# A change to a kernel

A Trainium2 kernel in raw Bass. Each change is traced through the code before it is run; then its result is given, and at the end why.

## The inputs

From the reference program:

~~~python
D_MODEL = 1024
BATCH = 1
SEQ = 1024
DEPTH = 1
DEC_BATCH = 8
DEC_SEQ = 8
PAST_LEN = 8192
PAGE_SIZE = 128
RW_HEAD = 64
RW_HEADS = D_MODEL // 128
RW_DIM = RW_HEADS * RW_HEAD
RW_DECAY_LORA = 64
RW_A_LORA = 64
RW_GATE_LORA = 128
RW_LN_EPS = 64e-5
RW_COLS = 3 * RW_DIM + RW_DECAY_LORA + RW_A_LORA + RW_GATE_LORA
SSM_DIM = D_MODEL
SSM_HEAD = 64
SSM_HEADS = SSM_DIM // SSM_HEAD
SSM_GROUPS = 2
SSM_STATE = 128
SSM_CONV = 4
SSM_CHUNK = 128
SSM_CONV_DIM = SSM_DIM + 2 * SSM_GROUPS * SSM_STATE
SSM_COLS = SSM_DIM + SSM_CONV_DIM + SSM_HEADS
GATE_COLS = 2 * D_MODEL
IN_COLS = RW_COLS + SSM_COLS + GATE_COLS
PEER_HEADS = 8
PEER_NKEYS = 128
PEER_EXPERTS = PEER_NKEYS * PEER_NKEYS
PEER_TOPK = 16
PEER_DKEY = 256
PEER_BLOCK = 128
NORM_EPS = 1e-6
kernel_name = 'rwkv7_mamba2_peer_hybrid_step'
~~~

The reference program's inputs, by name, type and shape:

~~~text
x_prompt: float32 [1, 1024, 1024]
x_sample: float32 [8, 8, 1024]
c_prompt: float32 [1, 1024]
c_sample: float32 [8, 1024]
state_shift: float32 [1, 8, 1024]
state_wkv: float32 [1, 8, 8, 64, 64]
state_conv: float32 [1, 8, 3, 1536]
state_ssm: float32 [1, 8, 16, 64, 128]
w_ada: float32 [1, 1024, 6144]
b_ada: float32 [1, 6144]
norm1_g: float32 [1, 1024]
w_in: float32 [1, 1024, 6416]
rw_mu: float32 [1, 1792]
rw_w0: float32 [1, 512]
rw_w2: float32 [1, 64, 512]
rw_a0: float32 [1, 512]
rw_a2: float32 [1, 64, 512]
rw_g2: float32 [1, 128, 512]
rw_k_k: float32 [1, 512]
rw_k_a: float32 [1, 512]
rw_r_k: float32 [1, 8, 64]
rw_ln_w: float32 [1, 512]
rw_ln_b: float32 [1, 512]
ssm_conv_w: float32 [1, 4, 1536]
ssm_conv_b: float32 [1, 1536]
ssm_dt_bias: float32 [1, 16]
ssm_A_log: float32 [1, 16]
ssm_D: float32 [1, 16]
ssm_norm_w: float32 [1, 1024]
w_pa: float32 [1, 512, 1024]
w_pb: float32 [1, 1024, 1024]
w_out: float32 [1, 1024, 1024]
norm2_g: float32 [1, 1024]
peer_wq: float32 [1, 1024, 2048]
peer_keys: float32 [1, 8, 2, 128, 128]
peer_u: float32 [1, 16384, 1024]
peer_v: float32 [1, 16384, 1024]
final_g: float32 [1024]
w_ada_f: float32 [1024, 2048]
b_ada_f: float32 [2048]
~~~

## The kernel

This version passes the check below. Parts that the changes do not touch are left out, as marked.

~~~python
from contextlib import ExitStack
import numpy as np
import concourse.bass as bass
from concourse import mybir
F32 = mybir.dt.float32
F32R = mybir.dt.float32r
I32 = mybir.dt.int32
U32 = mybir.dt.uint32
ALU = mybir.AluOpType
ACT = mybir.ActivationFunctionType
AX = mybir.AxisListType
P = 128
D = 1024
KC = D // P
SEQ = 1024
NSEQ, DSEQ = 8, 8
T = SEQ + NSEQ * DSEQ
TX = 1 + SEQ + NSEQ * (DSEQ + 1)
TXE = TX + TX % 2
NCOND = 1 + NSEQ
RH, RD = 8, 64
RDIM = RH * RD
NPAIR = RDIM // P
SH, SD, SG, SN = 16, 64, 2, 128
# ... lines 25 to 31 left out
CL = 64
NCH = SEQ // CL
SL = 128
# ... lines 35 to 40 left out
PCOLS = {}
_at = 0
for _name, _n in (("b_ada", 64), ("norm1_g", 8), ("norm2_g", 8), ("final_g", 8), ("mu_lora", 2),
                  ("conv_w", 48), ("conv_b", 12), ("ssm_norm_w", 8), ("ln_w", 4), ("ln_b", 4)):
    PCOLS[_name] = slice(_at, _at + _n)
    _at += _n
NPAR = _at
RWP_MU, RWP_W0, RWP_A0, RWP_KK, RWP_KA, RWP_RK = 0, 3, 4, 5, 6, 7
SH1, SC1, GT1, SH2, SC2, GT2, SHF, SCF = (8 * i for i in range(8))
ROW = 4 * P + D
ROW_V = 2 * P
ROW_RUNS = ((0, ROW_V + D), (P, ROW_V + D), (ROW_V, ROW_V + D + P), (ROW_V, ROW))
# ... lines 53 to 58 stand in the diff
    def __init__(self, sem, *steps, lead=1):
        self.sem, self.steps, self.n, self.lead = sem, list(steps), len(steps), lead
        assert len(set(steps)) == len(steps), steps
        self.next = 0
    def inc(self, step):
        assert self.steps[self.next % self.n] == step, (self.steps[self.next % self.n], step)
        self.next += 1
        return self.sem, 1
    def done(self, step, rounds=0):
        return rounds * self.n + self.steps.index(step) + 1
    def credit(self, eng):
        eng.sem_inc(self.sem, self.n * self.lead)
    def now(self, step, r):
        return r * self.n + (self.n * self.lead + self.steps.index(step) + 1)
    def before(self, step, r):
        return self.earlier(step, 1, r)
    def earlier(self, step, m, r):
# ... lines 76 to 81 stand in the diff
    return ap.rearrange("p a b -> p (a b)")
def banked(ps):
    return flat(ps[:, :, :])[:, BANKED_AT:BANKED_AT + T]
class Core:
    def __init__(self, nc, ctx, io):
        self.nc, self.ctx, self.io, self.sems, self.old = nc, ctx, io, [], []
    def sem(self, name):
        self.sems.append(self.nc.alloc_semaphore(name=name))
        return self.sems[-1]
# ... lines 91 to 94 left out
        self.nc.clear_and_free_semaphores(self.old)
        self.old = []
    def twin(self, name, shape, at=None):
        if at is None:
            at = self.nc.sbuf_base - 4 * int(np.prod(shape[1:]))
# ... lines 100 to 107 stand in the diff
    return k.nc.vector.scalar_tensor_tensor(out=k.mod[:, at:at + 8, :], in0=k.mod[:, at:at + 8, :], scalar=1.0,
                                            in1=bc(k.par[:, PCOLS[g]].unsqueeze(2), [P, 8, NCOND]),
                                            op0=ALU.add, op1=ALU.mult)
def phase_start(k, pj, low_at):
# ... lines 112 to 114 left out
    with ExitStack() as ctx:
        sb = lambda n, s, dt=F32: ctx.enter_context(nc.sbuf_tensor(n, s, dt))
        cT = k.cT
        ce = sb("ce", [P, KC, NCOND])
# ... lines 119 to 122 left out
        sq = nc.alloc_sbuf_tensor_at("norm1_sq", [P, 2, T], dtype=F32, offset=low_at)
        total = nc.alloc_sbuf_tensor_at("norm1_sq_sum", [P, T], dtype=F32, offset=low_at + 8 * T)
        rstd = sb("norm1_rstd", [P, T])
        ps = [ctx.enter_context(nc.psum_tensor(f"ada_ps{i}", [P, 512], F32)) for i in range(2)]
# ... lines 127 to 137 left out
        s_silu = k.sem("cond_silu_step")
# ... lines 139 to 144 left out
        s_sq = k.sem("norm1_square_done")
        s_add = k.sem("norm1_square_added")
        s_sum = k.sem("norm1_summed")
        s_r = k.sem("norm1_rstd_step")
# ... lines 149 to 155 left out
        with nc.Block() as block:
# ... lines 157 to 176 left out
            def _(act):
                act.wait_ge(s_c, 16)
                nc.scalar.activation(ce[:, :, :], cT[:, :, :], ACT.Exp, scale=-1.0).then_inc(s_exp, 1)
# ... lines 180 to 206 left out
            def _(pool):
# ... lines 208 to 214 left out
                nc.gpsimd.affine_select(out=k.ident[:, :], in_=k.ident[:, :], compare_op=ALU.not_equal, fill=1.0,
                                        base=0, pattern=[[-1, P]], channel_multiplier=1).then_inc(s_const, 1)
# ... lines 217 to 325 left out
CONV_IN = PADP + SEQ + NSEQ * (PADP + DSEQ)
# ... lines 327 to 335 left out
        self.whole, self.size, self.at = whole, size, 0
# ... lines 337 to 345 left out
class Projection:
    def __init__(self, k, ctx, xh, xl):
        nc = k.nc
        self.k, self.xh, self.xl = k, xh, xl
        sb = lambda n, s, dt=F32: ctx.enter_context(nc.sbuf_tensor(n, s, dt))
# ... lines 351 to 355 left out
        self.ps = ctx.enter_context(nc.psum_tensor("in_ps", [P, 5, 512], F32))
# ... lines 357 to 378 left out
        def at(part):
            a, b = EXT_CHUNKS[part]
            return self.ps[0:cols, 4, 256 * parity:256 * parity + b - a] if part == 2 else self.ps[0:cols, 2 * parity + part, 0:b - a]
# ... lines 382 to 443 left out
def phase_inputs(k, pj):
    nc, io = k.nc, k.io
    with ExitStack() as ctx:
        keep = ctx.enter_context(nc.sbuf_tensor("pre_keep", [P, T], F32))
        rp = ctx.enter_context(nc.sbuf_tensor("rwp_rp", [P, NPAIR * 8], F32))
        lw = ctx.enter_context(nc.sbuf_tensor("rwp_lw", [P, NPAIR, 2, P], F32))
        SIZE = 3 * TX + 13 * T
        arena = ctx.enter_context(nc.sbuf_tensor("pre_arena", [P, SIZE], F32))
        c_ = Slices(arena, SIZE)
        e, acc, sg = ([c_.take(P, CONV_IN) for i in range(2)] for n in range(3))
# ... lines 454 to 456 left out
        dx = c_.take(SH, TX)
        dkeep, dtx, ex, sq, poly = (c_.take(SH, T) for n in range(5))
        rec = dx[:, 0:T]
        rows = c_.take(SH, 3, T)
# ... lines 461 to 464 left out
        linv, lprev, cs, kk, rn, t1, kp, gate = (r_.take(P, T) for n in range(8))
        sw, a, lam = (x[:, i, 0:T] for i in range(3))
        bonus = cs
# ... lines 468 to 483 left out
        cw, cb = k.par[:, PCOLS["conv_w"]], k.par[:, PCOLS["conv_b"]]
# ... lines 485 to 490 left out
        PE = Progress(k.sem("rwp_pe"), "gate", "zw", "za", "norm", "bonus")
        AC = Progress(k.sem("rwp_act"), "gate", "sw", "a", "lam", "linv", "lprev", "ln", "rn")
        DV = Progress(k.sem("rwp_dve"), "sub", "mix", "kkr", "sq", "cs", "csx", "norm_floor", "am", "kp", "kk",
                      "b", "rk", "ends", "outs", "bonus")
# ... lines 495 to 505 left out
                        sp.wait_ge(CD.sem, CD.now("silu", m - 2))
# ... lines 507 to 568 left out
                def product(lhsT, rhs, step):
                    for a0, b0 in TOK_CHUNKS_BANKED:
                        mm = nc.tensor.matmul(pa[:, a0:b0], lhsT, rhs[:, a0:b0], start=True, stop=True)
                    mm.then_inc(*PE.inc(step))
# ... lines 573 to 577 left out
                            pe.wait_ge(DV.sem, DV.before("bonus", r))
                            product(lw[:, r, 1, :], lora[:, 1, :], "gate")
                        elif j == 1:
                            pe.wait_ge(AC.sem, AC.now("gate", r))
# ... lines 582 to 587 left out
                            pe.wait_ge(DV.sem, DV.now("sq", r))
# ... lines 589 to 619 left out
                        act.wait_ge(CD.sem, CD.before("silu", 2 * r))
# ... lines 621 to 629 left out
                        act.wait_ge(CD.sem, CD.now("silu", m))
# ... lines 631 to 655 left out
                    act.wait_ge(DV.sem, DV.before("bonus", r))
# ... lines 657 to 662 left out
                    act.wait_ge(PE.sem, PE.now("gate", r))
# ... lines 664 to 680 left out
                    act.wait_ge(AC.sem, AC.now("ln", r))
                    ac.activation(rn, rn, ACT.Exp, scale=-0.5).then_inc(*AC.inc("rn"))
                    evac(4)
                    act.wait_ge(AC.sem, AC.now("gate", r))
# ... lines 685 to 690 left out
                    act.wait_ge(DV.sem, DV.now("bonus", r))
# ... lines 692 to 742 left out
                        dve.wait_ge(CA.sem, CA.now("sigmoid", m))
                        s_ = sg[h][:, 0:CONV_OUT]
                        v.tensor_tensor(s_, a_, s_, ALU.mult).then_inc(*CD.inc("silu"))
# ... lines 746 to 764 left out
                    v.tensor_tensor(rn, kk, kk, ALU.mult).then_inc(*DV.inc("sq"))
# ... lines 766 to 769 left out
                    dve.wait_ge(PE.sem, PE.now("norm", r))
# ... lines 771 to 793 left out
                    dve.wait_ge(PE.sem, PE.now("bonus", r))
                    v.tensor_tensor(bonus, pa[:, 0:T], q[:, 2, :], ALU.mult).then_inc(*DV.inc("bonus"))
def halves():
    return slice(0, 64), slice(64, 128)
# ... lines 798 to 810 left out
    for rows in halves():
# ... lines 812 to 848 left out
    def __init__(self, k, ctx, tag, h, other=None):
        sb = lambda n, s: ctx.enter_context(k.nc.sbuf_tensor(f"{tag}_{n}{h}", s, F32))
# ... lines 851 to 858 left out
    nc, PE, AC, DV, h = k.nc, b.PE, b.AC, b.DV, ch.h
    ps = b.ps
    heads = [(p_, rows) for p_ in range(NPAIR) for rows in halves()]
# ... lines 862 to 867 left out
    for p_, rows in heads:
# ... lines 869 to 874 left out
    for p_, rows in heads:
        mm = nc.tensor.matmul(four(BANK_M)[rows, p_, :], in5[rows, KA, p_, :], in5[rows, BT, p_, :], start=True, stop=True)
# ... lines 877 to 880 left out
        for p_, rows in heads:
# ... lines 882 to 890 left out
        for p_, rows in heads:
# ... lines 892 to 895 left out
        for p_, rows in heads:
# ... lines 897 to 902 left out
    nc, PE, AC, h = k.nc, b.PE, b.AC, ch.h
# ... lines 904 to 913 left out
    v, PE, DV, h = k.nc.vector, b.PE, b.DV, ch.h
# ... lines 915 to 940 left out
        part = lambda ap: ap[:, :, needed]
# ... lines 942 to 950 left out
    def __init__(self, k, ctx, tag, levels, chunks, after_pe, after_act, after_dve, sets=1):
        sb = lambda n, s: ctx.enter_context(k.nc.sbuf_tensor(f"{tag}_{n}", s, F32))
# ... lines 953 to 956 left out
        self.ps = ctx.enter_context(k.nc.psum_tensor(f"{tag}_ps", [P, 8, 512], F32))
        each = lambda steps: [f"{s}_{h}" for h in chunks for s in steps]
        self.PE = Progress(k.sem(f"{tag}_pe"), *in_turn_steps(chunks, ["mt", "m", "tok"], [["mx"], ["xmx"]], levels), *each(after_pe))
        self.AC = Progress(k.sem(f"{tag}_act"), *in_turn_steps(chunks, ["tok"], [["mx"]], levels), *each(after_act))
        self.DV = Progress(k.sem(f"{tag}_dve"), *inverse_steps(chunks, levels), *each(after_dve))
class RwSampleBuffers:
    def __init__(self, k, ctx, b, chunk, levels):
        self.chunk, self.ps, self.rhs, self.u = chunk, b.ps, b.rhs, b.u
        after = lambda *steps: [f"{s}_0" for s in steps]
        self.PE = Progress(k.sem("rws_pe"), *in_turn_steps((0,), ["mt", "m", "tok"], [["mx"], ["xmx"]], levels),
                           *after("rhs", "u", "y", "s"))
        self.AC = Progress(k.sem("rws_act"), *in_turn_steps((0,), ["tok"], [["mx"]], levels), *after("u", "y"))
        self.DV = Progress(k.sem("rws_dve"), *inverse_steps((0,), levels),
                           *after("rhs", "umask", "s_add", "s"))
# ... lines 971 to 976 left out
        self.k, self.in5, self.S = k, right("in", [P, 5, NPAIR, CL]), right("state", [P, NSEQ, NPAIR, CL])
# ... lines 978 to 986 left out
        self.inx = [right(f"in{i}", [P, NXBC, SL]) for i in range(3)]
        self.rows = [right(f"rows{i}", [SH, 3, SL]) for i in range(2)]
        self.csb = [csb0, right("cs_all1", [P, SH, SL])]
# ... lines 990 to 996 left out
        rows = self.k.io["ssd_rows"]
# ... lines 998 to 1001 left out
        for q, part in enumerate(halves()):
            eng.dma_start(self.d[part, :], bc(self.k.io["ssm_D"][q:q + 1, :], [64, KC])).then_inc(self.k.s_d, 16)
def phase_rw_prompt(k, rws, ssd):
    nc, io = k.nc, k.io
    BANK_Y, BANK_S, BANK_MOD = 0, 1, 2
    with ExitStack() as ctx:
        b = RwBuffers(k, ctx, "rwc", LEVELS, (0, 1), [], [], [], sets=2)
        PE, AC, DV = b.PE, b.AC, b.DV
# ... lines 1010 to 1013 left out
        sb = lambda n, s: ctx.enter_context(nc.sbuf_tensor(f"rwc_{n}", s, F32))
        in5 = [k.first_chunk] + [sb(f"in{i}", [P, 5, NPAIR, CL]) for i in range(1, 4)]
        S = sb("state", [P, NPAIR, CL])
# ... lines 1017 to 1029 left out
        heads = [(p_, rows) for p_ in range(NPAIR) for rows in halves()]
# ... lines 1031 to 1048 left out
        with nc.Block() as block:
# ... lines 1050 to 1266 left out
            def _(dve):
# ... lines 1268 to 1294 left out
                def sample_inputs_masked():
                    dve.wait_ge(rws.s_in, 32)
                    n = 2 * NPAIR // KR_PIECES
                    src = rws.in5[:, 0:2, :, :].rearrange("p q a t -> p (q a) t").unsqueeze(2)
# ... lines 1299 to 1332 left out
def phase_ssd_prompt(k, ssd, smp, ob, d, z):
    nc, io = k.nc, k.io
    with ExitStack() as ctx:
        sb = lambda n, s: ctx.enter_context(nc.sbuf_tensor(f"sp_{n}", s, F32))
        two = lambda n, s: [sb(f"{n}{i}", s) for i in range(2)]
        inx, rows, csb, s_x, s_in = ssd.inx, ssd.rows, ssd.csb, ssd.s_x, ssd.s_in
        col = two("col", [P, 3, SH])
        cb = two("cb", [P, SG, SL])
        btok = two("btok", [P, SG, SN])
        xt = two("xt", [P, SH, SD])
        xd = two("xd", [P, SH, SD])
        w = two("w", [P, SH, SL])
        ce = two("ce", [P, SH, SL])
        end = two("end", [P, SH])
        S = sb("state", [P, SH, SD])
        ps = ctx.enter_context(nc.psum_tensor("sp_ps", [P, 8, 512], F32))
        cview = ps[:, 0, 0:3 * SH].rearrange("p (q h) -> p q h", q=3)
        bcv = ps[:, 1, :].rearrange("p (i g m) -> p i g m", i=2, g=SG)
        xv = ps[:, 2:4, :].rearrange("p a b -> p (a b)").rearrange("p (h m) -> p h m", h=SH)
        yv = ps[:, 4:6, :].rearrange("p a b -> p (a b)").rearrange("p (a l) -> p a l", a=KC)
# ... lines 1353 to 1360 left out
        with nc.Block() as block:
# ... lines 1362 to 1365 left out
                        sp.wait_ge(DB.sem, DB.done("skip", c - 3))
                    ssd.load_x(sp, c)
                    sp.wait_ge(PF.sem, PF.done("col", c - 2))
# ... lines 1369 to 1424 left out
                        act.wait_ge(DF.sem, DF.done("xd", c - 2))
                    a.activation(ce[h][:, :, :], csb[h][:, :, :], ACT.Exp).then_inc(*AF.inc("excs"))
                    act.wait_ge(PF.sem, PF.done("col", c))
                    a.activation(col[h][:, 0:2, :], cview[:, 0:2, :], ACT.Copy)
                    a.activation(col[h][:, 2, :], cview[:, 2, :], ACT.Exp).then_inc(*AF.inc("col"))
                    act.wait_ge(PF.sem, PF.done("bc", c))
                    a.activation(btok[h][:, :, :], bcv[:, 1, :, :], ACT.Copy).then_inc(*AF.inc("btok"))
                    act.wait_ge(AF.sem, AF.done("col", c))
# ... lines 1433 to 1438 left out
            def _(dve):
                v = nc.vector
                def front(c):
                    h = c % 2
                    dve.wait_ge(AF.sem, AF.done("btok", c))
                    v.tensor_tensor(cb[h][:, :, :], bcv[:, 0, :, :], bc(k.ssd_mask[:, :].unsqueeze(1), [P, SG, SL]),
                                    ALU.mult).then_inc(*DF.inc("cb"))
# ... lines 1446 to 1448 left out
                    v.tensor_tensor(xt[h][:, :, :], xv, bc(col[h][:, 0, :].unsqueeze(2), [P, SH, SD]), ALU.mult).then_inc(*DF.inc("x"))
                    dve.wait_ge(DF.sem, DF.done("x", c))
                    v.tensor_tensor(xd[h][:, :, :], xt[h][:, :, :], bc(col[h][:, 2, :].unsqueeze(2), [P, SH, SD]), ALU.mult).then_inc(*DF.inc("xd"))
                    v.tensor_copy(end[h][:, :], ce[h][:, :, SL - 1]).then_inc(*DF.inc("end"))
                    dve.wait_ge(DF.sem, DF.done("end", c))
                    for g in range(SG):
                        hh = slice(8 * g, 8 * g + 8)
                        last = v.tensor_tensor(ce[h][:, hh, :], ce[h][:, hh, :], bc(inx[c % 3][:, 10 + g:11 + g, :], [P, 8, SL]), ALU.mult)
                    last.then_inc(*DF.inc("ce"))
                    dve.wait_ge(AF.sem, AF.done("dec", c))
                    for g in range(SG):
                        hh = slice(8 * g, 8 * g + 8)
                        last = v.tensor_tensor(w[h][:, hh, :], w[h][:, hh, :], bc(cb[h][:, g:g + 1, :], [P, 8, SL]), ALU.mult)
                    last.then_inc(*DF.inc("w"))
                def back(c):
# ... lines 1464 to 1468 left out
                    last.then_inc(*DB.inc("skip"))
                    v.tensor_tensor(S[:, :, :], S[:, :, :], bc(end[h][:, :].unsqueeze(2), [P, SH, SD]), ALU.mult).then_inc(*DB.inc("decay"))
# ... lines 1471 to 1476 left out
                v.memset(S[:, :, :], 0.0).then_inc(s_S, 1)
# ... lines 1478 to 1490 left out
class SsdSampleInput:
    def __init__(self, k):
        L = NSEQ * DSEQ
        self.k = k
        self.inx, self.rows = k.lasting("ss_in", [P, NXBC, L]), k.lasting("ss_rows", [SH, 3, L])
        self.csb = k.lasting("ss_cs_all", [P, SH, L])
        self.s_in = k.sem("ss_in_loaded")
    def load(self, eng):
        io = self.k.io
        eng.dma_start(self.inx[:, :, :], io["xbc"][:, :, SEQ:T].rearrange("a p t -> p a t")).then_inc(self.s_in, 16)
        eng.dma_start(self.rows[:, :, :], io["ssd_rows"][:, :, SEQ:T]).then_inc(self.s_in, 16)
        one_row = io["ssd_rows"][:, 1:2, SEQ:T].rearrange("h o t -> o h t")
        eng.dma_start(self.csb[:, :, :], bc(one_row, [P, SH, NSEQ * DSEQ])).then_inc(self.s_in, 16)
# ... lines 1504 to 1512 left out
def rw_post_load(k, eng, p_, y, gate, bonus):
    h = p_ % 2
    eng.dma_start(y[h][:, :].rearrange("p (c t) -> p c t", t=CL),
                  k.io["rw_y"][:, :, p_, :].rearrange("c p t -> p c t")).then_inc(k.s_rw_in[h], 16)
    eng.dma_start(gate[h][:, :], k.io["rw_gate"][p_]).then_inc(k.s_rw_in[h], 16)
    eng.dma_start(bonus[h][:, :], k.io["rw_bonus"][p_]).then_inc(k.s_rw_in[h], 16)
def phase_ssd_samples_and_post(k, smp, oa, ob, d, z, mw):
# ... lines 1520 to 1525 stand in the diff
        y, gate, bonus = ([sb(f"{n}{i}", [P, T]) for i in range(2)] for n in ("y", "gate", "bonus"))
        S = sb("state", [P, NSEQ, SH, SD])
        col = sb("col", [P, 3, SH])
        cb = sb("cb", [P, SG, L])
        btok = sb("btok", [P, SG, SN])
# ... lines 1531 to 1549 stand in the diff
        s_sm = k.sem("ss_state_matmul")
        s_dec = k.sem("ss_state_decayed")
# ... lines 1552 to 1569 stand in the diff
            def _(sp):
                rw_post_load(k, sp, 0, y, gate, bonus)
                sp.dma_start(S[:, :, :, :].rearrange("p s h m -> p s (h m)"), io["ssmT"].rearrange("s n m -> n s m")).then_inc(s_S, 16)
# ... lines 1573 to 1579 stand in the diff
                    sp.dma_start(io["ssm_out"][1 + s0:3 + s0].rearrange("s n m -> n s m"),
                                 S[:, s0:s0 + 2, :, :].rearrange("p s h m -> p s (h m)")).then_inc(s_out, 16)
# ... lines 1582 to 1616 stand in the diff
                        for i, o_ in out:
                            nc.tensor.matmul(o_, xt[0:L, i, :], w[0:L, i, :], start=True, stop=False)
                        for s in range(NSEQ):
                            t = slice(DSEQ * s, DSEQ * s + DSEQ)
                            for i, o_ in out:
                                mm = nc.tensor.matmul(o_[:, t], S[:, s, i, :], ce[:, i, t], start=False, stop=s == NSEQ - 1)
                    return mm
# ... lines 1624 to 1633 left out
                for i in range(3):
                    mm = nc.tensor.matmul(cview[0:L, i, :], rows[:, i, :], k.ident[0:SH, 0:SH], start=True, stop=True)
                mm.then_inc(*PE.inc("col"))
                for g in range(SG):
                    nc.tensor.matmul(bcv[0:L, 0, g, 0:L], inx[:, 8 + g, :], inx[:, 10 + g, :], start=True, stop=True)
                    mm = nc.tensor.transpose(bcv[0:L, 1, g, :], inx[:, 8 + g, :], k.ident[:, :])
                mm.then_inc(*PE.inc("bc"))
# ... lines 1641 to 1713 stand in the diff
                a.activation(col[0:L, 0:2, :], cview[0:L, 0:2, :], ACT.Copy)
# ... lines 1715 to 1786 stand in the diff
                    for g in range(SG):
                        n = 2 * s + g
# ... lines 1789 to 1847 stand in the diff
    oa_r, ob_r, x1_r, xa_r = rounded
    as_f = lambda ap: ap.bitcast(F32)
    with ExitStack() as ctx:
        sb = lambda n, s, dt=F32: ctx.enter_context(nc.sbuf_tensor(f"mg_{n}", s, dt))
# ... lines 1852 to 1864 left out
        sq, total, tmp = [oa[:, i, :] for i in range(2)], oa[:, 2, :], oa[:, 3, :]
        ps = [ctx.enter_context(nc.psum_tensor(f"mg_ps{i}", [P, 3, 512], F32)) for i in range(2)]
# ... lines 1867 to 1878 left out
        s_sq = k.sem("mg_square_done")
        s_add = k.sem("mg_square_added")
        s_sum = k.sem("mg_squares_summed")
        s_r = k.sem("mg_rstd_step")
        s_a = k.sem("mg_scaled")
        PE = Progress(k.sem("mg_pe"), "a", "b")
        AC = Progress(k.sem("mg_act"), "ga", "gb")
        DV = Progress(k.sem("mg_dve"), "a", "b", "sum")
# ... lines 1887 to 1892 left out
        with nc.Block() as block:
            @block.sync
            def _(sp):
                def load_out(m):
                    sp.dma_start(wo[m % 4], io["w_out"][m]).then_inc(s_wo[m % 4], 16)
                def load_x(i):
                    part = slice(4 * i, 4 * i + 4)
                    sp.dma_start(x1[:, part, :], io["xT"][:, part, :]).then_inc(s_x[i], 16)
                for m in range(KC):
# ... lines 1902 to 1906 left out
                    if m >= 2:
                        sp.wait_ge(DV.sem, DV.done("sum", m - 2))
# ... lines 1909 to 1918 left out
                sp.wait_ge(DV.sem, DV.done("sum", KC - 1))
# ... lines 1920 to 1938 left out
            def _(pe):
                def product(out, wh, wl, xh, xl, n, ready):
                    for kc in range(n):
                        ready(kc)
                        for i, (w, x) in enumerate(((wh, xh), (wh, xl), (wl, xh))):
                            for a, b in TOK_CHUNKS_BANKED:
                                mm = nc.tensor.matmul(out[:, a:b], w[:, kc, :], x[:, kc, a:b], start=kc == 0 and i == 0,
                                                      stop=kc == n - 1 and i == 2)
                    return mm
# ... lines 1948 to 1966 left out
                        pe.wait_ge(DV.sem, DV.done("sum", KC - 1))
# ... lines 1968 to 2007 left out
                    act.wait_ge(DV.sem, DV.done("sum", kc))
# ... lines 2009 to 2023 left out
            def _(dve):
                v = nc.vector
                subtract = lambda out, in0, in1: v.tensor_tensor(out, in0, in1, ALU.subtract)
# ... lines 2027 to 2050 left out
                def scale(m):
                    a = k.mod[:, SC2 + m, :]
                    smp = token_views(x1[:, m, :])[1]
                    dve.wait_ge(s_xs[m], 16)
                    dve.wait_ge(s_sq, m + 1)
                    v.tensor_scalar(x1[:, m, 0:SEQ], x1[:, m, 0:SEQ], a[:, 0:1], None, ALU.mult).then_inc(s_a, 1)
                    v.tensor_tensor(smp, smp, bc(a[:, 1:NCOND].unsqueeze(2), [P, NSEQ, DSEQ]), ALU.mult).then_inc(s_a, 1)
# ... lines 2058 to 2078 left out
GTILES = 4
TG = GTILES * P
TD = T - TG
NTILE = -(-T // P)
LAST = T - (NTILE - 1) * P
NEG = -3.0e38
def phase_scores(k, early, x1, rstd, xg, xd, val, idx):
    nc, io = k.nc, k.io
    NQ = 2 * PH
    with ExitStack() as ctx:
# ... lines 2089 to 2113 left out
        with nc.Block() as block:
# ... lines 2115 to 2168 left out
            def _(act):
# ... lines 2170 to 2182 left out
                def high(kc):
# ... lines 2184 to 2188 left out
                    name, x, to, of = parts[2]
# ... lines 2190 to 2248 left out
                    def done(step):
                        dve.wait_ge(DV.sem, DV.done(step, i))
# ... lines 2251 to 2275 left out
TB = 64
NTB = TD // TB
BATCH = 8
SPREAD_GROUPS = 6
TOPK_GROUPS = 8
DTILES = NTILE - 1 - GTILES
SCORE_GROUPS = 3
# ... lines 2283 to 2288 left out
class EarlyGroups:
# ... lines 2290 to 2310 left out
    def more_buffers(self, ctx):
        right = lambda n: ctx.enter_context(self.k.nc.sbuf_tensor(f"eg_{n}", [P, KC, P], F32R, side="right"))
# ... lines 2313 to 2315 left out
    def banks(self, ctx, tag, count=RING):
        ps = [ctx.enter_context(self.k.nc.psum_tensor(f"{tag}_psa{i}", [P, 512], F32)) for i in range(count)]
# ... lines 2318 to 2548 left out
                    def done(S_, step):
                        dve.wait_ge(S_.sem, S_.now(step, j if S_ is EX else jj))
                        dve.reg_alu(two, two, 2, ALU.max)
# ... lines 2552 to 3234 left out
~~~

## The check

Each version is built for the chip and then run in the instruction-level simulator with its race detector on. The run must end, and the outputs must be finite and agree with the reference within bounds. A version can fail by a data race, a semaphore race, a deadlock, NaN or inf, wrong values, a read of memory that it has not written, or a refusal by the build. The simulator fills memory that was never written with NaN and refuses most reads of bytes that still belong to an earlier tile.

## Change 1, to the kernel above

~~~diff
--- before.py
+++ after.py
@@ -53,6 +53,8 @@
 ROW_ACT = (0, P, ROW_V + D, ROW_V + D + P)
 COPY_STRAIGHT, COPY_LOOP, COPY_CHUNK = 1, 2, 3
 EXT_CHUNKS = ((0, 512), (512, 842), (842, TXE))
+COL_TILE = 32
+COL_TILES = P // COL_TILE
 BANKED_AT = 224
 TOK_CHUNKS_BANKED = ((0, 512 - BANKED_AT), (512 - BANKED_AT, 1024 - BANKED_AT), (1024 - BANKED_AT, T))
 class Progress:
@@ -76,6 +78,8 @@
         return r * self.n + (self.steps.index(step) + 1 + self.n * (self.lead - m))
     def back(self, n, m, r):
         return self.now(self.steps[n - m], r) if n >= m else self.before(self.steps[n - m], r)
+def col_tile(q, rows=COL_TILE):
+    return slice(COL_TILE * q, COL_TILE * q + rows)
 def bc(ap, shape):
     return ap.broadcast_to(shape)
 def flat(ap):
@@ -100,8 +104,6 @@
         return self.nc.alloc_sbuf_tensor_at(name, shape, dtype=F32R, offset=at)
     def lasting(self, name, shape, dt=F32):
         return self.ctx.enter_context(self.nc.sbuf_tensor(name, shape, dt))
-COL_TILE = 32
-COL_TILES = P // COL_TILE
 ADA_FIRST = 16
 ADA_STEP = (64 - ADA_FIRST) // NCH
 def scale_gain(k, at, g):
@@ -1520,6 +1522,12 @@
     nc, io = k.nc, k.io
     L = NSEQ * DSEQ
     GT = KC // SG
+    QT = T // COL_TILES
+    CENTER_AT, SPREAD_AT = 448, 240
+    CENTER_CHUNKS = ((0, 512 - CENTER_AT), (512 - CENTER_AT, 1024 - CENTER_AT), (1024 - CENTER_AT, T))
+    SPREAD_CHUNKS = ((0, 0, QT), (1, QT, 2 * QT), (2, 2 * QT, 1024 - SPREAD_AT), (2, 1024 - SPREAD_AT, 3 * QT), (3, 3 * QT, T))
+    SLOT = {"rw0": 0, "rw1": 1, "so0": 0, "rw2": 1, "rw3": 2, "so1": 0}
+    REUSED = {"so0": "rw0", "rw2": "rw1", "so1": "so0"}
     with ExitStack() as ctx:
         sb = lambda n, s: ctx.enter_context(nc.sbuf_tensor(f"ss_{n}", s, F32))
         inx, rows, csb = smp.inx, smp.rows, smp.csb
@@ -1531,19 +1539,25 @@
         arena = sb("arena", [P, 3 * T])
         heads_of = lambda at, n: arena[:, at:at + SH * n].rearrange("p (h m) -> p h m", h=SH)
         xt, w, ce = heads_of(0, SD), heads_of(SH * SD, L), heads_of(SH * (SD + L), L)
-        sq, rs = [arena[:, i * T:(i + 1) * T] for i in range(2)], arena[:, 2 * T:3 * T]
+        sq = [arena[:, i * T:(i + 1) * T] for i in range(3)]
         xd = sb("xd", [P, SH, SD])
         end = sb("end", [P, NSEQ, SH])
         xm = [sb(f"xm{i}", [P, SH, SD]) for i in range(2)]
-        sg = sb("sigmoid", [P, T])
-        rw_rs = sb("rw_rs", [P, T])
+        ysq = sb("rw_square", [P, T])
+        rs = sb("rstd", [P, 3, QT])
+        center = sb("center", [P, P])
+        pick = sb("pick", [P, COL_TILES, P])
         ps = ctx.enter_context(nc.psum_tensor("ss_ps", [P, 2, 512], F32))
-        ps_so3 = ctx.enter_context(nc.psum_tensor("po_so_ps", [P, 3, 512], F32))
-        ps_so, ps_rw = banked(ps_so3), banked(ctx.enter_context(nc.psum_tensor("po_rw_ps", [P, 3, 512], F32)))
+        ps_sp3 = ctx.enter_context(nc.psum_tensor("po_spread_ps", [P, 3, 512], F32))
+        ps_ce3 = ctx.enter_context(nc.psum_tensor("po_center_ps", [P, 3, 512], F32))
+        spread_ps = flat(ps_sp3[:, :, :])[:, SPREAD_AT:SPREAD_AT + T]
+        center_ps = flat(ps_ce3[:, :, :])[:, CENTER_AT:CENTER_AT + T]
+        sum_ps = ps_ce3[:, 0, 0:QT]
         cview = ps[:, 0, 0:3 * SH].rearrange("p (q h) -> p q h", q=3)
         bcv = ps[:, 1, :].rearrange("p (i g m) -> p i g m", i=2, g=SG)
-        xv = ps_so3[:, 0:2, :].rearrange("p a b -> p (a b)").rearrange("p (h m) -> p h m", h=SH)
-        yv = ps_so3[:, 0, :].rearrange("p (a l) -> p a l", a=KC)
+        xv = ps_sp3[:, 0:2, :].rearrange("p a b -> p (a b)").rearrange("p (h m) -> p h m", h=SH)
+        yv = ps[:, 0, :].rearrange("p (a l) -> p a l", a=KC)
+        pair_sum = k.pairones[:, 64 - COL_TILE // 2:64 + COL_TILE // 2]
         s_S = k.sem("ss_state_loaded")
         s_out = k.sem("ss_state_stored")
         s_xm = k.sem("ss_masked_x")
@@ -1552,18 +1566,25 @@
         s_add = k.sem("ss_state_added")
         s_skip = k.sem("ss_y_gated")
         s_gp = k.sem("so_prompt_gated")
-        s_r = k.sem("so_rstd_step")
         s_n = k.sem("so_scaled")
+        s_pick = k.sem("po_pick_step")
+        s_ctr = k.sem("po_center_step")
+        s_silu = k.sem("so_silu_done")
+        s_sq = k.sem("so_square_done")
+        s_cp = k.sem("ro_centered_kept")
+        s_ysq = k.sem("ro_square_done")
+        s_cen = k.sem("ro_centered")
+        s_used = k.sem("so_square_summed")
+        s_norm = k.sem("ro_normed")
+        s_bonus = k.sem("ro_bonus_added")
+        s_gate = k.sem("ro_gated")
         PE = Progress(k.sem("ss_pe"), "col", "bc", "x", "y")
         AC = Progress(k.sem("ss_act"), "excs", "col", "btok", "dec")
-        DV = Progress(k.sem("ss_dve"), "cb", "x", "diff", "end", "ce", "xd", "w", "skip")
-        RP = Progress(k.sem("ro_pe"), "mean", "var")
-        RA = Progress(k.sem("ro_act"), "sq", "ln", "rstd")
-        RD_ = Progress(k.sem("ro_dve"), "center", "norm", "bonus", "gate")
-        SP = Progress(k.sem("so_pe"), "sum")
-        SA = Progress(k.sem("so_act"), "sigmoid")
-        SQ = Progress(k.sem("so_square"), "sq")
-        SU = Progress(k.sem("so_silu"), "silu")
+        DV = Progress(k.sem("ss_dve"), "cb", "x", "diff", "min", "end", "ce", "xd", "w", "dx", "skip")
+        SUM = Progress(k.sem("po_sum"), "rw0", "rw1", "so0", "rw2", "rw3", "so1")
+        LN = Progress(k.sem("po_ln"), "rw0", "rw1", "so0", "rw2", "rw3", "so1")
+        RS = Progress(k.sem("po_rstd"), "rw0", "rw1", "so0", "rw2", "rw3", "so1")
+        SPR = Progress(k.sem("po_spread"), "rw0", "rw1", "so0", "rw2", "rw3", "so1")
         at_of = lambda eng: (lambda S_, step: eng.wait_ge(S_.sem, S_.done(step)))
         with nc.Block() as block:
             @block.sync
@@ -1573,7 +1594,7 @@
                 rw_post_load(k, sp, 1, y, gate, bonus)
                 mw.load(sp, 0, mw.wa, mw.wb, mw.s_w)
                 for p_ in range(2, NPAIR):
-                    sp.wait_ge(RD_.sem, RD_.done("gate", p_ - 2))
+                    sp.wait_ge(s_gate, p_ - 1)
                     rw_post_load(k, sp, p_, y, gate, bonus)
                 for s0 in range(0, NSEQ, 2):
                     sp.wait_ge(s_add, 2 * (s0 + 2))
@@ -1582,35 +1603,62 @@
                 sp.wait_ge(s_out, 16 * (NSEQ // 2))
             @block.gpsimd
             def _(pool):
+                g = nc.gpsimd
+                g.memset(center[:, :], 0.0).then_inc(s_ctr, 1)
+                g.memset(pick[:, :, :], 0.0).then_inc(s_pick, 1)
+                pool.wait_ge(s_ctr, 1)
+                for i, part in enumerate(halves()):
+                    g.memset(center[part, part], -1.0 / RD).then_inc(s_ctr, 1)
+                    pool.wait_ge(s_ctr, i + 2)
+                g.tensor_tensor(center[:, :], center[:, :], k.ident[:, :], ALU.add).then_inc(s_ctr, 1)
+                pool.wait_ge(s_pick, 1)
+                for i in range(2):
+                    g.affine_select(out=pick[:, :, 64 * i:64 * i + 64], in_=pick[:, :, 64 * i:64 * i + 64], compare_op=ALU.not_equal,
+                                    fill=1.0, base=-(COL_TILE // 2) * i, pattern=[[-COL_TILE, COL_TILES], [0, 64]],
+                                    channel_multiplier=1).then_inc(s_pick, 1)
+                    pool.wait_ge(s_pick, i + 2)
                 k.clear_retired()
-                for i in range(KC):
-                    pool.wait_ge(SA.sem, SA.done("sigmoid", i))
-                    nc.gpsimd.tensor_tensor(z[:, i, :], z[:, i, :], sg[:, :], ALU.mult).then_inc(*SU.inc("silu"))
                 pool.wait_ge(PE.sem, PE.done("y"))
                 pool.wait_ge(DV.sem, DV.done("end"))
                 for s in range(NSEQ):
-                    nc.gpsimd.tensor_tensor(S[:, s, :, :], S[:, s, :, :], bc(end[:, s, :].unsqueeze(2), [P, SH, SD]),
-                                            ALU.mult).then_inc(s_dec, 1)
+                    g.tensor_tensor(S[:, s, :, :], S[:, s, :, :], bc(end[:, s, :].unsqueeze(2), [P, SH, SD]), ALU.mult).then_inc(s_dec, 1)
             @block.tensor
             def _(pe):
                 at = at_of(pe)
-                def product(out, ones, src, start, stop):
-                    for a, b in TOK_CHUNKS_BANKED:
-                        mm = nc.tensor.matmul(out[:, a:b], ones, src[:, a:b], start=start, stop=stop)
-                    return mm
-                def mean(p_):
+                def centered(p_):
                     pe.wait_ge(k.s_rw_in[p_ % 2], 48 * (p_ // 2 + 1))
                     if p_:
-                        pe.wait_ge(RA.sem, RA.done("ln", p_ - 1))
-                    product(ps_rw, k.pairones[:, :], y[p_ % 2], True, True).then_inc(*RP.inc("mean"))
-                def var(p_):
-                    pe.wait_ge(RA.sem, RA.done("sq", p_))
-                    product(ps_rw, k.pairones[:, :], rw_rs, True, True).then_inc(*RP.inc("var"))
-                def total(i):
-                    pe.wait_ge(SQ.sem, SQ.done("sq", i))
-                    if i == GT:
-                        pe.wait_ge(s_r, 1)
-                    product(ps_so, k.ones[:, :], sq[i % 2], i % GT == 0, i % GT == GT - 1).then_inc(*SP.inc("sum"))
+                        pe.wait_ge(s_ysq, p_)
+                        pe.wait_ge(s_cp, p_)
+                    else:
+                        pe.wait_ge(s_ctr, 4)
+                    for a, b in CENTER_CHUNKS:
+                        mm = nc.tensor.matmul(center_ps[:, a:b], center[:, :], y[p_ % 2][:, a:b], start=True, stop=True)
+                    mm.then_inc(s_cen, 1)
+                def quarter_sums(ones, src, start, stop):
+                    for q in range(COL_TILES):
+                        mm = nc.tensor.matmul(sum_ps[col_tile(q), :], ones, src[:, q * QT:q * QT + QT], start=start, stop=stop)
+                    return mm
+                def head_sums(p_, last_ln):
+                    if last_ln:
+                        at(LN, last_ln)
+                    pe.wait_ge(s_ysq, p_ + 1)
+                    quarter_sums(pair_sum, ysq, True, True).then_inc(*SUM.inc(f"rw{p_}"))
+                def group_sums(g, last_ln):
+                    at(LN, last_ln)
+                    for i in range(GT * g, GT * g + GT):
+                        pe.wait_ge(s_sq, i + 1)
+                        mm = quarter_sums(k.ones[:, 0:COL_TILE], sq[i % 3], i % GT == 0, i % GT == GT - 1)
+                        if i % GT < GT - 1:
+                            mm.then_inc(s_used, 1)
+                    mm.then_inc(*SUM.inc(f"so{g}"))
+                def spread(of, read):
+                    at(RS, of)
+                    if read:
+                        pe.wait_ge(*read)
+                    for q, a, b in SPREAD_CHUNKS:
+                        mm = nc.tensor.matmul(spread_ps[:, a:b], pick[:, q, :], rs[:, SLOT[of], a - q * QT:b - q * QT], start=True, stop=True)
+                    mm.then_inc(*SPR.inc(of))
                 def heads(lo, hi):
                     for pair in range(lo // 2, hi // 2):
                         out = [(2 * pair + q, yv[rows, pair, :]) for q, rows in enumerate(halves())]
@@ -1641,73 +1689,71 @@
                 for i in range(KC):
                     mm = nc.tensor.transpose(xv[0:L, 2 * i:2 * i + 2, :].rearrange("p h m -> p (h m)"), inx[:, i, :], k.ident[:, :])
                 mm.then_inc(*PE.inc("x"))
-                mean(0)
+                centered(0)
                 pe.wait_ge(s_S, 16)
                 at(DV, "w")
-                heads(0, 4)
-                var(0)
-                heads(4, 8)
-                mean(1)
-                heads(8, 12)
-                var(1)
-                heads(12, 16).then_inc(*PE.inc("y"))
-                mean(2)
+                heads(0, 8)
+                head_sums(0, None)
+                centered(1)
+                heads(8, 16).then_inc(*PE.inc("y"))
+                head_sums(1, "rw0")
+                pe.wait_ge(s_pick, 3)
+                spread("rw0", None)
                 at(AC, "btok")
                 at(DV, "xd")
+                at(DV, "skip")
                 states(0)
-                total(0)
+                spread("rw1", (s_norm, 1))
                 states(1)
-                total(1)
-                var(2)
+                group_sums(0, "rw1")
+                centered(2)
                 states(2)
-                total(2)
                 states(3)
-                mean(3)
-                total(3)
+                spread("so0", (s_norm, 2))
+                head_sums(2, "so0")
+                centered(3)
                 states(4)
-                total(4)
                 states(5)
-                var(3)
-                total(5)
+                head_sums(3, "rw2")
                 states(6)
-                total(6)
                 states(7)
-                total(7)
+                group_sums(1, "rw3")
+                spread("rw2", (s_n, GT))
+                spread("rw3", (s_norm, 3))
+                spread("so1", (s_norm, 4))
             @block.scalar
             def _(act):
                 a = nc.scalar
                 at = at_of(act)
-                def sigmoid(i):
+                def silu(i):
                     act.wait_ge(k.s_z[i // 4], 128)
-                    if i:
-                        act.wait_ge(SU.sem, SU.done("silu", i - 1))
-                    a.activation(sg[:, :], z[:, i, :], ACT.Sigmoid).then_inc(*SA.inc("sigmoid"))
+                    a.activation(z[:, i, :], z[:, i, :], ACT.Silu).then_inc(s_silu, 1)
                 def centered_square(p_):
-                    act.wait_ge(RD_.sem, RD_.done("center", p_))
+                    act.wait_ge(s_cen, p_ + 1)
                     if p_:
-                        act.wait_ge(RD_.sem, RD_.done("norm", p_ - 1))
-                    a.activation(rw_rs[:, :], y[p_ % 2][:, :], ACT.Square).then_inc(*RA.inc("sq"))
-                def rw_rstd(p_):
-                    act.wait_ge(RP.sem, RP.done("var", p_))
-                    a.activation(rw_rs[:, :], ps_rw[:, 0:T], ACT.Ln, scale=1.0 / RD, bias=k.const[:, 1:2]).then_inc(*RA.inc("ln"))
-                    act.wait_ge(RA.sem, RA.done("ln", p_))
-                    a.activation(rw_rs[:, :], rw_rs[:, :], ACT.Exp, scale=-0.5).then_inc(*RA.inc("rstd"))
+                        at(SUM, f"rw{p_ - 1}")
+                    a.activation(ysq[:, :], center_ps, ACT.Square).then_inc(s_ysq, 1)
+                    a.activation(y[p_ % 2][:, :], center_ps, ACT.Copy).then_inc(s_cp, 1)
+                def ln(of, count, eps):
+                    at(SUM, of)
+                    if of in REUSED:
+                        at(SPR, REUSED[of])
+                    a.activation(rs[:, SLOT[of], :], sum_ps, ACT.Ln, scale=1.0 / count, bias=k.const[:, eps:eps + 1]).then_inc(*LN.inc(of))
+                def rstd(of):
+                    at(LN, of)
+                    a.activation(rs[:, SLOT[of], :], rs[:, SLOT[of], :], ACT.Exp, scale=-0.5).then_inc(*RS.inc(of))
                 def masked_x(s):
                     if s >= 2:
                         act.wait_ge(s_sm, 2 * (s - 1))
                     a.activation(xm[s % 2][0:L, :, :], xd[0:L, :, :], ACT.Copy, scale=k.seq_rows[0:L, s:s + 1]).then_inc(s_xm, 1)
                 def square(i):
                     act.wait_ge(s_gp, i + 1)
-                    if i >= 2:
-                        act.wait_ge(SP.sem, SP.done("sum", i - 2))
-                    a.activation(sq[i % 2], ob[:, i, :], ACT.Square).then_inc(*SQ.inc("sq"))
-                def so_rstd(g):
-                    act.wait_ge(SP.sem, SP.done("sum", GT * g + GT - 1))
-                    if g:
-                        act.wait_ge(s_n, GT)
-                    a.activation(rs, ps_so[:, 0:T], ACT.Ln, scale=1.0 / (GT * P), bias=k.const[:, 0:1]).then_inc(s_r, 1)
-                    act.wait_ge(s_r, 2 * g + 1)
-                    a.activation(rs, rs, ACT.Exp, scale=-0.5).then_inc(s_r, 1)
+                    reused = i - 3
+                    if reused == GT - 1:
+                        at(SUM, "so0")
+                    elif reused >= 0:
+                        act.wait_ge(s_used, reused + 1 - reused // GT)
+                    a.activation(sq[i % 3], ob[:, i, :], ACT.Square).then_inc(s_sq, 1)
                 act.wait_ge(smp.s_in, 48)
                 a.activation(ce, csb[:, :, :], ACT.Exp).then_inc(*AC.inc("excs"))
                 at(PE, "col")
@@ -1715,72 +1761,74 @@
                 a.activation(col[0:L, 2, :], cview[0:L, 2, :], ACT.Exp).then_inc(*AC.inc("col"))
                 at(PE, "bc")
                 a.activation(btok[0:L, :, :], bcv[0:L, 1, :, :], ACT.Copy).then_inc(*AC.inc("btok"))
-                sigmoid(0)
-                sigmoid(1)
-                at(DV, "diff")
+                silu(0)
+                silu(1)
+                at(DV, "min")
                 a.activation(w[0:L, :, :], w[0:L, :, :], ACT.Exp).then_inc(*AC.inc("dec"))
+                silu(2)
                 centered_square(0)
-                sigmoid(2)
-                sigmoid(3)
-                rw_rstd(0)
-                centered_square(1)
-                sigmoid(4)
-                sigmoid(5)
-                rw_rstd(1)
+                silu(3)
+                silu(4)
+                silu(5)
                 at(DV, "xd")
                 masked_x(0)
                 masked_x(1)
-                sigmoid(6)
-                sigmoid(7)
-                centered_square(2)
+                centered_square(1)
+                silu(6)
+                silu(7)
+                ln("rw0", RD, 1)
+                ln("rw1", RD, 1)
+                rstd("rw0")
+                rstd("rw1")
                 act.wait_ge(s_skip, 1)
                 square(0)
                 square(1)
+                square(2)
                 masked_x(2)
-                rw_rstd(2)
+                square(3)
                 masked_x(3)
-                square(2)
-                square(3)
+                ln("so0", GT * P, 0)
+                rstd("so0")
+                centered_square(2)
+                square(4)
                 masked_x(4)
+                square(5)
+                masked_x(5)
                 centered_square(3)
-                masked_x(5)
-                so_rstd(0)
-                square(4)
-                square(5)
-                rw_rstd(3)
+                square(6)
                 masked_x(6)
+                ln("rw2", RD, 1)
+                ln("rw3", RD, 1)
                 masked_x(7)
-                square(6)
                 square(7)
-                so_rstd(1)
+                ln("so1", GT * P, 0)
+                rstd("rw2")
+                rstd("rw3")
+                rstd("so1")
             @block.vector
             def _(dve):
                 v = nc.vector
                 at = at_of(dve)
                 lnw, lnb = k.par[:, PCOLS["ln_w"]], k.par[:, PCOLS["ln_b"]]
                 nw = k.par[:, PCOLS["ssm_norm_w"]]
-                def center(p_):
-                    dve.wait_ge(RP.sem, RP.done("mean", p_))
-                    yt = y[p_ % 2][:, :]
-                    v.scalar_tensor_tensor(out=yt, in0=ps_rw[:, 0:T], scalar=-1.0 / RD, in1=yt, op0=ALU.mult,
-                                           op1=ALU.add).then_inc(*RD_.inc("center"))
                 def gated(p_):
                     yt, h = y[p_ % 2][:, :], p_ % 2
-                    dve.wait_ge(RA.sem, RA.done("rstd", p_))
-                    v.scalar_tensor_tensor(out=yt, in0=yt, scalar=lnw[:, p_:p_ + 1], in1=rw_rs[:, :], op0=ALU.mult,
-                                           op1=ALU.mult).then_inc(*RD_.inc("norm"))
-                    dve.wait_ge(RD_.sem, RD_.done("norm", p_))
+                    at(SPR, f"rw{p_}")
+                    dve.wait_ge(s_cp, p_ + 1)
+                    v.scalar_tensor_tensor(out=yt, in0=yt, scalar=lnw[:, p_:p_ + 1], in1=spread_ps, op0=ALU.mult,
+                                           op1=ALU.mult).then_inc(s_norm, 1)
+                    dve.wait_ge(s_norm, p_ + 1)
                     v.scalar_tensor_tensor(out=yt, in0=yt, scalar=lnb[:, p_:p_ + 1], in1=bonus[h][:, :], op0=ALU.add,
-                                           op1=ALU.add).then_inc(*RD_.inc("bonus"))
-                    dve.wait_ge(RD_.sem, RD_.done("bonus", p_))
-                    v.tensor_tensor(oa[:, p_, :], yt, gate[h][:, :], ALU.mult).then_inc(*RD_.inc("gate"))
+                                           op1=ALU.add).then_inc(s_bonus, 1)
+                    dve.wait_ge(s_bonus, p_ + 1)
+                    v.tensor_tensor(oa[:, p_, :], yt, gate[h][:, :], ALU.mult).then_inc(s_gate, 1)
                 def gate_prompt(i):
-                    dve.wait_ge(SU.sem, SU.done("silu", i))
+                    dve.wait_ge(s_silu, i + 1)
                     v.tensor_tensor(ob[:, i, 0:SEQ], ob[:, i, 0:SEQ], z[:, i, 0:SEQ], ALU.mult).then_inc(s_gp, 1)
                 def scale(g):
-                    dve.wait_ge(s_r, 2 * g + 2)
+                    at(SPR, f"so{g}")
                     for j in range(GT * g, GT * g + GT):
-                        v.scalar_tensor_tensor(out=ob[:, j, :], in0=ob[:, j, :], scalar=nw[:, j:j + 1], in1=rs,
+                        v.scalar_tensor_tensor(out=ob[:, j, :], in0=ob[:, j, :], scalar=nw[:, j:j + 1], in1=spread_ps,
                                                op0=ALU.mult, op1=ALU.mult).then_inc(s_n, 1)
                 def add_state(s):
                     dve.wait_ge(s_dec, s + 1)
@@ -1789,59 +1837,43 @@
                         sv = S[:, s, 8 * g:8 * g + 8, :]
                         dve.wait_ge(s_sm, n + 1)
                         v.tensor_tensor(sv, sv, ps[:, n % 2, :].rearrange("p (h m) -> p h m", h=8), ALU.add).then_inc(s_add, 1)
+                by_group = lambda ap: ap.rearrange("p (g h) l -> p g h l", g=SG)
                 at(AC, "btok")
                 v.tensor_tensor(cb[0:L, :, :], bcv[0:L, 0, :, 0:L], bc(k.ssd_mask_smp[0:L, 0:L].unsqueeze(1), [L, SG, L]),
                                 ALU.mult).then_inc(*DV.inc("cb"))
                 at(PE, "x")
                 v.tensor_tensor(xt[0:L, :, :], xv[0:L, :, :], bc(col[0:L, 0, :].unsqueeze(2), [L, SH, SD]), ALU.mult).then_inc(*DV.inc("x"))
-                for i in range(SH):
-                    last = v.tensor_scalar(w[0:L, i, :], csb[0:L, i, :], col[0:L, 1, i:i + 1], 0.0, ALU.subtract, ALU.min)
-                last.then_inc(*DV.inc("diff"))
+                v.tensor_tensor(w[0:L, :, :], csb[0:L, :, :], bc(col[0:L, 1, :].unsqueeze(2), [L, SH, L]), ALU.subtract).then_inc(*DV.inc("diff"))
+                at(DV, "diff")
+                v.tensor_scalar(w[0:L, :, :], w[0:L, :, :], 0.0, None, ALU.min).then_inc(*DV.inc("min"))
                 at(AC, "excs")
                 v.tensor_copy(end[:, :, :], ce[:, :, DSEQ - 1:L:DSEQ].rearrange("p h s -> p s h")).then_inc(*DV.inc("end"))
                 at(DV, "end")
-                for g in range(SG):
-                    hh = slice(8 * g, 8 * g + 8)
-                    last = v.tensor_tensor(ce[:, hh, :], ce[:, hh, :], bc(inx[:, 10 + g:11 + g, :], [P, 8, L]), ALU.mult)
-                last.then_inc(*DV.inc("ce"))
+                v.tensor_tensor(by_group(ce), by_group(ce), bc(inx[:, 10:12, :].unsqueeze(2), [P, SG, 8, L]), ALU.mult).then_inc(*DV.inc("ce"))
                 v.tensor_tensor(xd[0:L, :, :], xt[0:L, :, :], bc(col[0:L, 2, :].unsqueeze(2), [L, SH, SD]), ALU.mult).then_inc(*DV.inc("xd"))
                 at(AC, "dec")
-                for g in range(SG):
-                    hh = slice(8 * g, 8 * g + 8)
-                    last = v.tensor_tensor(w[0:L, hh, :], w[0:L, hh, :], bc(cb[0:L, g:g + 1, :], [L, 8, L]), ALU.mult)
-                last.then_inc(*DV.inc("w"))
-                center(0)
-                gate_prompt(0)
-                gate_prompt(1)
-                gated(0)
-                center(1)
-                gate_prompt(2)
-                gate_prompt(3)
-                gated(1)
-                gate_prompt(4)
-                gate_prompt(5)
-                gate_prompt(6)
-                gate_prompt(7)
+                v.tensor_tensor(by_group(w[0:L]), by_group(w[0:L]), bc(cb[0:L, :, :].unsqueeze(2), [L, SG, 8, L]), ALU.mult).then_inc(*DV.inc("w"))
+                v.tensor_tensor(ob[:, :, SEQ:T], inx[:, 0:KC, :], bc(d[:, :].unsqueeze(2), [P, KC, L]), ALU.mult).then_inc(*DV.inc("dx"))
+                for i in range(KC):
+                    gate_prompt(i)
                 at(PE, "y")
-                for i in range(KC):
-                    last = v.scalar_tensor_tensor(out=ob[:, i, SEQ:T], in0=inx[:, i, :], scalar=d[:, i:i + 1], in1=yv[:, i, :],
-                                                  op0=ALU.mult, op1=ALU.add)
-                last.then_inc(*DV.inc("skip"))
+                at(DV, "dx")
+                v.tensor_tensor(ob[:, :, SEQ:T], ob[:, :, SEQ:T], yv, ALU.add).then_inc(*DV.inc("skip"))
                 at(DV, "skip")
                 v.tensor_tensor(ob[:, :, SEQ:T], ob[:, :, SEQ:T], z[:, :, SEQ:T], ALU.mult).then_inc(s_skip, 1)
-                center(2)
+                gated(0)
                 add_state(0)
+                gated(1)
                 add_state(1)
-                gated(2)
                 add_state(2)
                 add_state(3)
-                center(3)
+                scale(0)
                 add_state(4)
                 add_state(5)
-                scale(0)
+                add_state(6)
+                gated(2)
+                add_state(7)
                 gated(3)
-                add_state(6)
-                add_state(7)
                 scale(1)
 def phase_merge(k, oa, ob, x1, xa, rounded, rstd, mw):
     nc, io = k.nc, k.io
~~~

### Trace

1. The diff, hunk by hunk.
 - `COL_TILE = 32` and `COL_TILES = 4` move up, and `col_tile` slices 32 partitions.
 - Locals: QT = 1088/4 = 272, new chunk tables, and `SLOT` and `REUSED` for three `rs` slots.
 - SBUF: `sg` and `rw_rs` go. `ysq`, `rs`, `center` and `pick` come, and `sq` becomes three arena slices.
 - PSUM: `ps` has 2 banks, `ps_sp3` has 3 and `ps_ce3` has 3. `sum_ps` is `ps_ce3[:, 0, 0:QT]`, and `yv` moves to `ps[:, 0]`.
 - Semaphores: RP, RA, RD_, SP, SA, SQ, SU and `s_r` go. SUM, LN, RS, SPR and eleven plain ones come.
 - Sync: the reload waits on `s_gate`. Pool: it builds `center` and `pick`, and the silu product goes.
 - PE: `centered`, `head_sums`, `group_sums` and `spread`. ACT: Silu in place, Square plus Copy from PSUM, Ln and Exp on 272 columns.
 - - DVE: the mean subtraction goes, several loops become one or two operations each, and a `min` and a `dx` step are added.

2. Chunks against banks. CENTER_AT 448 gives flat columns 448..512, 512..1024 and 1024..1536, which is 64 columns in bank 0 of `ps_ce3` and then two full banks. The spread pieces are 240..512, 512..784, 784..1024, 1024..1056 and 1056..1328. No matmul crosses a bank. The `rs` slices run 0:272, 0:272, 0:240, 240:272 and 0:272, all inside QT.

3. Mathematics. `center` is -1/64 in two diagonal blocks plus the identity, so the product subtracts each head's mean. `pairones[:, 48:80]` has 16 columns per head (taking the name as block ones; its fill is left out). Rows 32q..32q+15 of `sum_ps` then hold head 0 and the next 16 hold head 1. The select tests p - 32q - 16i and fills 1 at zero, so pick row 32q+16i feeds columns 64i..64i+63. That matches. For group sums every row of one quadrant is equal. All 128 rows of `sum_ps` are written before Ln reads them.

4. Pool construction. The `center` memset sets `s_ctr` to 1, the blocks 2 and 3, and the add 4; PE waits for 4. `pick` gives `s_pick` 1, 2, 3, and PE waits for 3. Each overlapping Pool write waits for its predecessor. No PSUM operand goes to Pool.

5. Column-tiled sums. Four matmuls per source write quadrants 0..3 of one bank with M = 32. The Trainium skill's PSUM page limits a first-matmul clear to the written quadrants, so each quadrant's `start` at i % 4 == 0 leaves the others alone. No centered product sits inside a group, so no open sum loses its bits.

6. Does `yv` in `ps` bank 0 collide with `cview`? `heads` follows `at(DV, "w")`, which waited for AC `dec`, later than `col` on ACT. `states(0)` then overwrites bank 0 only after `at(DV, "skip")`, the last `yv` read. `xv` was read in `x`, before `w`, so `spread("rw0")` is free to write there. These are ordered.

7. Squares. `sq` covers xt, w and ce. `square(0)` follows `s_skip`, itself after PE `y`. For slot reuse, i=3 waits `s_used` 1, i=4 waits 2, i=5 waits 3, i=6 waits SUM so0, and i=7 waits 5-1 = 4, which is source 4's increment. Correct at each trip.

8. `rs` slots. so0 reuses slot 0 after SPR rw0, rw2 reuses slot 1 after SPR rw1, and so1 reuses slot 0 after SPR so0. Slot 2 belongs to rw3 alone. Issue order of SUM, LN, RS and SPR is rw0, rw1, so0, rw2, rw3, so1 in each program, so the asserts hold. `spread_ps` is rewritten only after `s_norm` 1, 2, then `s_n` 4, then `s_norm` 3, 4, each the previous reader's last increment.

9. Deadlock?
 - First: `head_sums(1)` needs LN rw0, which ACT reaches after `centered_square(1)`; `centered(1)` is earlier on PE.
 - Middle: `square(3)` needs `s_used` 1 from `group_sums(0)`, which needs `states(1)` and LN rw1, both reachable.
 - `head_sums(3)` needs LN rw2, after `masked_x(6)`, which needs `states(4)`. That is earlier on PE.
 - Last: `square(7)` needs `s_used` 4, after `states(7)`, whose mask is already issued. DVE runs add_state(6) before gated(2). The chain ends.

10. DVE operands. `by_group` operands have three free dimensions, and the broadcast has steps L, 0, 1. The norm and scale operations each take one PSUM tensor input. `min` waits `diff`, and `skip` waits `dx`. `Silu` is a listed activation; whether the simulator models it is not shown. SBUF growth is 2544 - 2176 = 368 floats, about 1.5 KB; the total cannot be formed.

11. Is `ps_ce3` bank 0 shared safely? It holds `sum_ps` (columns 0..272) and the first 64 centered columns. ACT issues `a.activation(ysq[:, :], center_ps, ACT.Square).then_inc(s_ysq, 1)` and then `a.activation(y[p_ % 2][:, :], center_ps, ACT.Copy).then_inc(s_cp, 1)`. `head_sums(0, None)` waits only `pe.wait_ge(s_ysq, p_ + 1)` and then writes `sum_ps[col_tile(q), :]`, all four quadrants of bank 0. The Copy may still be reading columns 448..512 there. `s_cp` is awaited only later, in `centered(1)`. Nothing orders this pair. `head_sums(2, "so0")` repeats it, since LN so0 precedes Copy 2 on ACT.

12. The other direction, `centered(2)` after `group_sums(0, "rw1")`. SUM so0 releases ACT's `ln("so0")`, a read of bank 0 columns 0..272. PE goes straight to `centered(2)`, whose waits are the reload, `s_ysq` 2 and `s_cp` 2. None of these follows LN so0, and no `at(LN, "so0")` stands before its write to bank 0 columns 448..512. A second unordered PE-write and ACT-read pair on one bank and quadrant.

13. Do disjoint columns save it? The Trainium skill's PSUM page says a TensorE write and a ScalarE read on one bank and quadrant collide even at disjoint columns. The passing code is consistent with that rule: DVE's `cb` waits for AC `btok`, although it reads other bytes of bank 1 than `btok` does. By contrast `head_sums(1)` and `head_sums(3)` are covered, since LN rw0 and LN rw2 follow Copy 1 and Copy 3 in ACT order.

14. Weighing. Values, counts and progress hold. What remains is bank 0 of `ps_ce3`: first `head_sums(0)` against Copy 0, then `centered(2)` against Ln so0, then `head_sums(2)` against Copy 2. No semaphore closes any of them. In time the first may miss, since `heads(0, 8)` runs long, but the ordering is absent. The forecast is a reported PSUM bank conflict; a pass would need a checker that compares bytes only or sees no overlap in time.

Verdict before the run: it fails with a data race (chance of passing: 35 in 100).

### Result

The version failed with a data race.

~~~text
PsumBankConflict: PSUM bank conflict (core 0): PE WRITE(po_center_ps) and the earlier Activation READ(po_center_ps) both use PSUM bank 5, partitions 0-31, and nothing orders them: the earlier instruction is Activation instruction #612 and engine PE is only synchronized with Activation instructions through #611.
Prior Instruction I-11230 : ACT Activation out=[dt.float32@ss_y0_set:[[1088, 128], [1, 1088]]] in=[dt.float32@po_center_ps_set+448:[[1536, 128], [1, 1088]], 0, 1, 0] func=ActivationFunctionType.Copy  update:S[ro_centered_kept]++1
Current Instruction I-10974 :  PE Matmult wait:S[ro_square_done]>=1 out=[dt.float32@po_center_ps_set:[[1536, 32], [1, 272]]] in=[dt.float32@ss_rw_square_set:[[1088, 128], [1, 272]], dt.float32@pairones_set+48:[[128, 128], [1, 32]]] start_tensor_calc=True stop_tensor_calc=True tile_size=(128, 32) tile_position=(0, 0) 
~~~

## Trying a fix

Step 11 found this fault: Activation #612 is Copy 0, updating `ro_centered_kept`; the matmul of `head_sums(0, None)` waits only on `ro_square_done`, hence #611. Bank 5 is bank 0 of `ps_ce3`. Steps 11 and 12 also name `head_sums(2)` and `centered(2)`; all three need waits.

~~~diff
--- before.py
+++ after.py
@@ -1644,4 +1644,5 @@
                         at(LN, last_ln)
                     pe.wait_ge(s_ysq, p_ + 1)
+                    pe.wait_ge(s_cp, p_ + 1)
                     quarter_sums(pair_sum, ysq, True, True).then_inc(*SUM.inc(f"rw{p_}"))
                 def group_sums(g, last_ln):
@@ -1707,4 +1708,5 @@
                 states(1)
                 group_sums(0, "rw1")
+                at(LN, "so0")
                 centered(2)
                 states(2)
~~~

`s_cp` at p_ + 1 puts every head sum after its Copy, and LN so0 puts `centered(2)` after the last read of the group sums. Neither wait closes a cycle: Copy p needs only earlier PE work, and LN so0 needs `states(1)` and `group_sums(0)`, both earlier on PE. No memory or count changes. A later fault hidden by the early stop, or wrong values, remains the risk. Chance of passing: 84 in 100.

The patched version passed the check.

The run confirms that the three pairs are ordered and no cycle arises; the patched version was not run on a chip. The patch cures the fault; the overlap of those TensorE writes with the ACT reads goes. No run tested the two hunks apart. In `head_sums(1)` and `head_sums(3)` the new wait adds nothing. "Copy p needs only earlier PE work" is false: Copy 2 also follows `act.wait_ge(s_skip, 1)`, which DVE increments. That increment follows PE `y`, which is earlier on PE, so it closes no cycle.

## Why change 1 failed

The rule that decides is conflict per bank and partitions, not per byte. The message states it, and the Trainium skill's page PSUM — Partial Sum Buffer agrees.

Before the change, `var` waited for RA `sq`, which followed DVE's `center` read, and `mean` waited for RA `ln`. So each product into `ps_rw` followed the last reader of the one before, and the group sums lay in the banks of `ps_so3`, apart from `ps_rw`.

A run on a chip could go wrong too: that page reports measured wrong data for a reader that overlaps in time.

The trace in hindsight. Step 11 decided the first pair and step 13 supplied the bank rule. The growth of 368 floats, the bank chunks and the `s_used` values 1, 2, 3 and 4 recount correctly.

Step 9 and the patch's argument about cycles lean on the left-out body of `states`, step 3 on the left-out fill of `pairones`. Step 14's remark that the first pair "may miss" in time was a guess; the message settles that missing order suffices.

The pair of step 12 and the repeat at `head_sums(2, "so0")` were never reported, since the check stopped at the first. The pass of the patched version bears out step 3's arithmetic and the progress argued in step 9, with the new waits in place, and answers step 10's doubts about `Silu` and the space total.

To carry over. When a change places two PSUM views in one bank, list every access to either view, reads and writes alike, and check that any two by different engines on the same 32-partition quadrant are ordered, even at disjoint columns. Where two activations read the same product, the first one's semaphore does not cover the second.
